# A change to a kernel

A Trainium2 kernel in Tile. Each change is traced through the code before it is run; then its result is given, and at the end why.

## The inputs

From the reference program:

~~~python
D_MODEL = 1024
BATCH = 1
SEQ = 128
DEPTH = 1
DEC_BATCH = 1
DEC_SEQ = 1024
PAST_LEN = 256
GRID_W = 64
N_HEADS_A = 4
HEAD_K = 128
HEAD_V = 128
D_A = N_HEADS_A * HEAD_V
CONV_K = 5
CHUNK = 64
N_GROUPS_B = 4
POOL_WINDOWS = (2, 4, 8, 16)
D_B = 512
GROUP_B = D_B // N_GROUPS_B
D_FF = 2816
N_MOD = 6
EPS = 1e-6
D_IN = 4 * D_A + 4 * N_HEADS_A + D_B + 2 * D_MODEL
kernel_name = "hybrid_deltanet_pool_diffusion_step"
_drawn_inputs = setup_inputs
def setup_inputs(seed: int = 0) -> dict:
    key = jax.random.key(seed)
    ks = jax.random.split(key, 24)
    f32 = jnp.float32
    def nrm(k, shape, scale):
        return jax.random.normal(k, shape, f32) * scale
    dt = jnp.exp(jax.random.uniform(ks[14], (DEPTH, 2, N_HEADS_A), f32, math.log(1e-3), math.log(1e-1)))
    return {
        'x_prompt': nrm(ks[0], (BATCH, SEQ, D_MODEL), 1.0),
        'x_sample': nrm(ks[1], (DEC_BATCH, DEC_SEQ, D_MODEL), 1.0),
        'state_delta': nrm(ks[2], (DEC_BATCH, DEPTH, 2, N_HEADS_A, HEAD_K, HEAD_V), HEAD_K ** -0.5),
        'c': nrm(ks[3], (DEC_BATCH, D_MODEL), 1.0),
        'c_ctx': nrm(ks[4], (D_MODEL,), 1.0),
        'w_mod': nrm(ks[5], (DEPTH, D_MODEL, N_MOD * D_MODEL), 0.5 * D_MODEL ** -0.5),
        'b_mod': nrm(ks[6], (DEPTH, N_MOD * D_MODEL), 0.01),
        'g_pre_mix': 1.0 + nrm(ks[7], (DEPTH, D_MODEL), 0.02),
        'g_post_mix': 1.0 + nrm(ks[8], (DEPTH, D_MODEL), 0.02),
        'g_pre_ffn': 1.0 + nrm(ks[9], (DEPTH, D_MODEL), 0.02),
        'g_post_ffn': 1.0 + nrm(ks[10], (DEPTH, D_MODEL), 0.02),
        'w_in': nrm(ks[11], (DEPTH, D_MODEL, D_IN), D_MODEL ** -0.5),
        'conv_w': nrm(ks[12], (DEPTH, CONV_K, 3 * D_A), CONV_K ** -0.5),
        'a_log': jnp.log(jax.random.uniform(ks[13], (DEPTH, 2, N_HEADS_A), f32, 1.0, 16.0)),
        'dt_bias': dt + jnp.log(-jnp.expm1(-dt)),
        'g_onorm': 1.0 + nrm(ks[15], (DEPTH, HEAD_V), 0.02),
        'w_a_proj': nrm(ks[16], (DEPTH, D_A, D_MODEL), D_A ** -0.5),
        'w_pool': nrm(ks[17], (DEPTH, N_GROUPS_B, GROUP_B, GROUP_B), GROUP_B ** -0.5),
        'pool_scale': 1.0 + nrm(ks[18], (DEPTH, D_B), 0.02),
        'w_b_proj': nrm(ks[19], (DEPTH, D_B, D_MODEL), D_B ** -0.5),
        'w_o': nrm(ks[20], (DEPTH, D_MODEL, D_MODEL), D_MODEL ** -0.5),
        'w_up': nrm(ks[21], (DEPTH, D_MODEL, 2 * D_FF), D_MODEL ** -0.5),
        'w_down': nrm(ks[22], (DEPTH, D_FF, D_MODEL), D_FF ** -0.5),
    }
def setup_inputs(seed=0):
    import zlib
    import numpy as np
    out = dict(_drawn_inputs(seed))
    spreads = {}
    factors = {'state_delta': 5.954,
     'b_mod': 2.935,
     'g_post_mix': 8.0,
     'g_pre_ffn': 22.248,
     'g_post_ffn': 32.565,
     'g_onorm': 37.376,
     'pool_scale': 25.844}
    for name, (base, spread) in spreads.items():
        noise = np.random.default_rng([zlib.crc32(name.encode()), seed]).standard_normal(out[name].shape)
        drawn = base * np.exp(spread * noise) if base else spread * noise
        out[name] = __import__('jax').numpy.asarray(drawn.astype(out[name].dtype))
    for name, factor in factors.items():
        out[name] = (out[name] * factor).astype(out[name].dtype)
    return out
~~~

## The kernel

This version passes the check below. Parts that the changes do not touch are left out, as marked.

~~~python
from collections import deque
from contextlib import ExitStack
import numpy as np
import concourse.bass as bass
import concourse.tile as tile
from concourse import mybir
from concourse._compat import with_exitstack
F32 = mybir.dt.float32
F32R = mybir.dt.float32r
AF = mybir.ActivationFunctionType
ALU = mybir.AluOpType
PSUM = bass.MemoryType.PSUM
DRAM = bass.MemoryType.DRAM
P = 128
# ... lines 15 to 18 left out
NT = T // P
CH = 384
# ... lines 21 to 66 left out
def hybrid_layer(ctx: ExitStack, tc: tile.TileContext, ins, outs, dbg=None):
    nc = tc.nc
    PE, DVE, ACT, POOL, SP = nc.tensor, nc.vector, nc.scalar, nc.gpsimd, nc.sync
# ... lines 70 to 96 left out
    def v3(ap, a, b, o=0):
        return ap[:, o:o + a * b].rearrange("p (a b) -> p a b", b=b)
    def bc_mid(ap, n):
        return ap.rearrange("p (o n) -> p o n", o=1).to_broadcast([ap.shape[0], n, ap.shape[1]])
    def bc_last(ap, n):
        return ap.rearrange("p (n o) -> p n o", o=1).to_broadcast([ap.shape[0], ap.shape[1], n])
# ... lines 103 to 105 left out
    lo_eng, w_dma = [DVE], [SP]
# ... lines 107 to 121 left out
    def w_split():
# ... lines 123 to 131 left out
        if n == P:
            v, t = (x[:, 0:w].rearrange("p (k n) -> p k n", k=8) for x, w in ((hi, 2 * P), (t, P)))
            ACT.activation(out=v[:, :, 0:16], in_=t, func=AF.Copy)
            lo_eng[0].tensor_tensor(out=v[:, :, 16:32], in0=t, in1=v[:, :, 0:16].bitcast(F32), op=ALU.subtract)
            wsplit[i] = (hi, lo)
            return
        ACT.activation(out=hi[:, 0:n], in_=t[:, 0:n], func=AF.Copy)
        lo_eng[0].tensor_tensor(out=lo[:, 0:n], in0=t[:, 0:n], in1=hi[:, 0:n].bitcast(F32), op=ALU.subtract)
# ... lines 140 to 152 left out
    def split(src, hi, lo, eng=DVE):
        ACT.activation(out=hi, in_=src, func=AF.Copy)
        eng.tensor_tensor(out=lo, in0=src, in1=hi.bitcast(F32), op=ALU.subtract)
    turn = [0]
    lo_alt = [DVE]
    def scaled(parts, src, hi, lo):
# ... lines 159 to 162 left out
        for a, b, scale, bias in parts:
            if odd:
                ACT.activation(out=t[:, a:b], in_=src[:, a:b], func=AF.Identity, scale=scale,
                               bias=bias if bias is not None else 0.0)
            elif bias is not None:
                DVE.tensor_scalar(out=t[:, a:b], in0=src[:, a:b], scalar1=scale, scalar2=bias, op0=ALU.mult, op1=ALU.add)
            else:
                DVE.tensor_scalar(out=t[:, a:b], in0=src[:, a:b], scalar1=scale, scalar2=None, op0=ALU.mult)
        def rest():
            ACT.activation(out=hi, in_=t, func=AF.Copy)
            eng = lo_alt[0] if odd else DVE
# ... lines 174 to 202 left out
    with tc.manual_schedule():
# ... lines 204 to 255 left out
        def wcol(src, off, nk, n=P):
            wq.append((src[:, :, off:off + n], (P, nk, n)))
# ... lines 258 to 298 left out
        pt = psd("cs")
        PE.transpose(pt[:, 0:16], csil, ident[0:16, 0:16])
        cT = const.tile([P, 8, 32], F32, name="cT")
        POOL.memset(cT, 0.0)
# ... lines 303 to 306 left out
        def vectors():
            pt = psd("vt")
            PE.transpose(pt[:, 0:nvec], vrow[0:nvec], ident[0:nvec, 0:nvec])
            ACT.copy(out=vcol, in_=pt[:, 0:nvec])
            PE.transpose(pt[:, P:P + 60], crw, ident[0:60, 0:60])
            ACT.copy(out=ccol, in_=pt[:, P:P + 60])
# ... lines 313 to 315 left out
        for t in pad:
            POOL.memset(t[:, 0:2], 0.0)
            POOL.memset(t[:, 130:132], 0.0)
            POOL.memset(t[:, 1156:1158], 0.0)
# ... lines 320 to 339 left out
        def mod_rows(v, part, g_name, slot_i):
# ... lines 341 to 343 left out
            for n in range(2):
                pm = psd("modr")
                PE.matmul(pm[0:2, :], cst[:, C_SEL:C_SEL + 2], part[:, n * 512:(n + 1) * 512], start=True, stop=True)
                cs = slice(n * 512, (n + 1) * 512)
                DVE.tensor_tensor(out=ga[:, cs], in0=pm[0:2, :], in1=ga[:, cs], op=ALU.add)
                DVE.tensor_tensor(out=ga[:, cs], in0=ga[:, cs], in1=gb[:, cs], op=ALU.mult)
# ... lines 350 to 415 left out
        def gemm(nk, act, evac, m=P, w=None, chunks=range(NCH)):
            hi, lo = w or w_get()
            for c in chunks:
                pt = psg()
                o = pt[0:m, 0:CH]
                for k in range(nk):
# ... lines 422 to 425 left out
                    PE.matmul(o, wl, a_hi, start=False, stop=(k == nk - 1))
# ... lines 427 to 436 left out
        def conv_task(dst, m):
# ... lines 438 to 440 left out
            def evac(c, o):
                if c == 0:
                    while old is not None and taps[old]:
                        bg.popleft()()
                    ACT.copy(out=pb[:, 2:130], in_=o[:, 0:128])
                    ACT.copy(out=pb[:, 132:388], in_=o[:, 128:384])
                else:
                    ACT.copy(out=pb[:, 4 + c * CH:4 + (c + 1) * CH], in_=o)
# ... lines 449 to 454 left out
            ACT.activation(out=dst[:, 0:n], in_=pb[:, 0:n], func=AF.Copy, scale=w[0])
# ... lines 456 to 499 left out
        def pool_ops(g, u):
# ... lines 501 to 510 left out
            for half in range(2):
                nr = GRID_H // 2
                a0 = T_CTX + half * nr * GRID_W
                va, vb = v3(t0, nr, LW), v3(t1, nr, LW)
                pads(va[:, :, 0:p], va[:, :, p + GRID_W:LW], out=va[:, :, p:p + GRID_W], in_=v3(u, nr, GRID_W, a0))
                yield
                yield from window_sum(va, vb, GRID_W, w, lambda t, a, b: t[:, :, a:b], v3(s, nr, GRID_W, a0))
            LH = GRID_H + w
            grid = v3(s, GRID_H, GRID_W, T_CTX)
            for half in range(2):
                ncol = GRID_W // 2
                va, vb = v3(t0, LH, ncol), v3(t1, LH, ncol)
                cs = slice(half * ncol, (half + 1) * ncol)
                if half == 0:
                    rc = slot(name="rc")
                    POOL.dma_start(out=rc[:, 0:T], in_=I["rc"][g:g + 1].to_broadcast([P, T]))
                pads(va[:, 0:p], va[:, p + GRID_H:LH], out=va[:, p:p + GRID_H, :], in_=grid[:, :, cs])
                yield
                yield from window_sum(va, vb, GRID_H, w, lambda t, a, b: t[:, a:b, :], grid[:, :, cs])
# ... lines 530 to 550 left out
        def u_task(g, early=None):
            u = slot(name="u")
            def evac(c, o):
                ACT.copy(out=u[:, c * CH:(c + 1) * CH], in_=o)
# ... lines 555 to 566 left out
        def ab_task():
            abt.append(slot(name="ab"))
            hl, _ = w_get()
            for c in range(NCH):
# ... lines 571 to 582 left out
                ACT.copy(out=abt[0][0:32, c * CH:(c + 1) * CH], in_=o)
        gcol = {}
        gc_d = dram.tile([72, P], F32, name="gc_d")
        def gate_prep(fill):
# ... lines 587 to 606 left out
            ACT.copy(out=ab, in_=both[:, 16:32])
# ... lines 608 to 610 left out
            DVE.tensor_tensor(out=w3(xa), in0=ab[:, 0:8, :], in1=bc_last(dtb, NT), op=ALU.add)
            ACT.activation(out=w3(beta), in_=ab[:, 8:16, :], func=AF.Sigmoid)
            DVE.scalar_tensor_tensor(out=ax, in0=xa, scalar=-1.0, in1=xa, op0=ALU.mult, op1=ALU.max)
            ACT.activation(out=e, in_=ax, func=AF.Exp, scale=-1.0)
# ... lines 615 to 627 left out
            DVE.tensor_tensor(out=w3(q), in0=w3(q), in1=bc_last(alg, NT), op=ALU.mult)
# ... lines 629 to 660 left out
        def decay(h, eng):
            D_next[h] = [slot(name="D") for _ in range(2)]
            for d in range(2):
                t = D_next[h][d]
                o = (d * 4 + h) * NT
                SP.dma_start(
                    out=v3(t, NT, P),
# ... lines 668 to 670 left out
            for d in range(2):
# ... lines 672 to 674 left out
                for c in range(0, NT, 3):
                    v = v3(t, 3, P, c * P)
                    eng.tensor_tensor(out=v, in0=v, in1=bc_last(gcol["gc"][:, o + c:o + c + 3], P), op=ALU.subtract)
# ... lines 678 to 683 left out
        def delta_head(h, fill, prev_final):
            def tk(t, c):
                o = tokpos(c * P)
                return t[:, o:o + P]
# ... lines 688 to 700 left out
            ssq = small([P, 16], "ssq", 2)
            kT = slot(name="kT")
            for c in range(NT):
                pt = psd("tr")
                PE.transpose(pt[:, 0:P], tk(kC, c), ident)
                PE.transpose(pt[:, 2 * P:3 * P], tk(qC, c), ident)
                DVE.tensor_copy(out=kT[:, c * P:(c + 1) * P], in_=pt[:, 0:P])
                j1 = small([P, P], "jk", 1)
                ACT.activation(out=j1, in_=pt[:, 0:P], func=AF.Square, accum_out=ssk[:, c:c + 1])
                j2 = small([P, P], "jk", 1)
                ACT.activation(out=j2, in_=pt[:, 2 * P:3 * P], func=AF.Square, accum_out=ssq[:, c:c + 1])
                fill(F_TR)
            ske = small([P, 16], "ske", 2)[:, 0:NT]
            sqe = small([P, 16], "sqe", 2)[:, 0:NT]
            rk = small([P, 16], "rk", 2)[:, 0:NT]
            DVE.tensor_scalar(out=ske, in0=ssk[:, 0:NT], scalar1=EPS, scalar2=None, op0=ALU.add)
            DVE.tensor_scalar(out=sqe, in0=ssq[:, 0:NT], scalar1=EPS, scalar2=None, op0=ALU.add)
            DVE.reciprocal(out=rk, in_=ske)
            bp, bn, bl = [], [], []
            for d in range(2):
                b1 = small([P, 16], f"bp{d}", 2)[:, 0:NT]
                b2 = small([P, 16], f"bn{d}", 2)[:, 0:NT]
                b3 = small([P, 16], f"bl{d}", 2)[:, 0:NT]
                DVE.tensor_tensor(out=b1, in0=gcs("beta", d), in1=rk, op=ALU.mult)
                DVE.tensor_scalar(out=b2, in0=b1, scalar1=-1.0, scalar2=None, op0=ALU.mult)
                DVE.tensor_tensor(out=b3, in0=b1, in1=gcs("edl", d), op=ALU.mult)
                bp.append(b1)
                bn.append(b2)
                bl.append(b3)
            W = [slot(name="W") for _ in range(2)]
            for c in range(NT):
                pt = psd("gk")
                PE.matmul(pt[:, 0:P], tk(kC, c), tk(kC, c), start=True, stop=True)
                PE.matmul(pt[:, P:2 * P], tk(kC, c), tk(qC, c), start=True, stop=True)
                fill(F_GK)
                cs = slice(c * P, (c + 1) * P)
                for d in range(2):
                    DVE.scalar_tensor_tensor(out=W[d][:, cs], in0=pt[:, 0:P], scalar=bn[d][:, c:c + 1],
                                             in1=IN[d][:, cs], op0=ALU.mult, op1=ALU.mult)
                for d in range(2):
                    DVE.tensor_tensor(out=IN[d][:, cs], in0=pt[:, P:2 * P], in1=IN[d][:, cs], op=ALU.mult)
            Wv = [v3(w, NT, P) for w in W]
            WD = slot(name="WD")
            WDv = WD[:, 0:2 * NT * 32].rearrange("p (d c s) -> p d c s", d=2, c=NT)
            for b in range(4):
                bs = slice(32 * b, 32 * b + 32)
                DVE.transpose(out=WDv[bs, 0], in_=Wv[0][bs, :, bs])
                ACT.copy(out=WDv[bs, 1], in_=Wv[1][bs, :, bs])
            for d in range(2):
                SP.dma_start(out=sw_d[d].rearrange("c b r s -> (b r) c s"), in_=WDv[:, d])
            WB, XB = slot(name="WB"), slot(name="XB")
            SP.dma_start(out=XB[0:72, 0:1024], in_=I["eye32"])
            SP.dma_start(out=WB[0:72, 0:1024], in_=sw_d.rearrange("d c b r s -> (d c b) (r s)"))
            nk = sqrt_cols(ske, NT, False)
            nq = sqrt_cols(sqe, NT, True)
            DVE.tensor_scalar(out=nq, in0=nq, scalar1=SCALE, scalar2=None, op0=ALU.mult)
            next(prev_final, None)
            fill(F_D1 * 0.4)
            pop(4)
            fill(F_D1 * 0.6)
            vT = slot(name="vT")
            wb = WB[0:72, 0:1024].rearrange("p (r s) -> p r s", s=32)
            xb = XB[0:72, 0:1024].rearrange("p (r c) -> p r c", c=32)
            tt = WD
            for s in range(31):
                n, m = 31 - s, s + 1
                o = tt[0:72, 0:n * m].rearrange("p (r c) -> p r c", c=m)
                DVE.tensor_tensor(out=o, in0=wb[:, s + 1:32, s:s + 1].to_broadcast([72, n, m]),
                                  in1=xb[:, s:s + 1, 0:m].to_broadcast([72, n, m]), op=ALU.mult)
                DVE.tensor_tensor(out=xb[:, s + 1:32, 0:m], in0=xb[:, s + 1:32, 0:m], in1=o, op=ALU.add)
                fill(F_SUB)
                if s == 8:
                    next(prev_final, None)
                    until(f"v{h}")
                    flush_bg()
                    silu_pending()
                    vC = qkvC.pop(h)[2]
                if s in (14, 16, 18):
                    c = 3 * (s // 2 - 7)
                    cs = slice(c * P, (c + 3) * P)
# ... lines 781 to 789 stand in the diff
            for d in range(2):
                POOL.memset(X[d][:, 0:T], 0.0)
            XT64 = slot(name="XT64")
            XT = v3(XT64, NT, 64)
            POOL.memset(XT64[:, 0:NT * 64], 0.0)
            XS = slot(name="XS")
            XDv = [v3(XS, NT, 32, d * NT * 32) for d in range(2)]
            XTbv, QTv = v3(XS, NT, 32, 2 * NT * 32), v3(XS, NT, 32, 3 * NT * 32)
            silu_pending(1)
            for d in range(2):
                SP.dma_start(out=XDv[d], in_=sx_d[d].rearrange("c b r s -> (b r) c s"))
            for b in range(4):
                bs = slice(32 * b, 32 * b + 32)
                SP.dma_start(out=Xv[1][bs, :, bs], in_=sx_d[1, :, b].rearrange("c r s -> r c s"))
            for b in range(2):
                bs = slice(32 * b, 32 * b + 32)
                SP.dma_start(out=XT[bs, :, bs], in_=sx_d[0, :, b].rearrange("c r s -> r c s"))
            pop(4)
            fill(F_D2)
            silu_pending(1)
            DVE.transpose(out=XTbv, in_=XDv[1])
            for b in range(4):
                bs = slice(32 * b, 32 * b + 32)
                DVE.transpose(out=Xv[0][bs, :, bs], in_=XDv[0][bs])
            for b in range(2):
                bs = slice(32 * b, 32 * b + 32)
                b2 = slice(64 + 32 * b, 96 + 32 * b)
                ACT.copy(out=XT[b2, :, bs], in_=XTbv[b2])
            fill(1000)
            l1a = psd("l1a")
            lv = v3(l1a, NT, 32)
            for c in range(NT):
                for p_, q_ in ((0, 1), (2, 3)):
                    pp, qq = slice(32 * p_, 32 * p_ + 32), slice(32 * q_, 32 * q_ + 32)
                    PE.matmul(lv[pp, c], Wv[1][qq, c, pp], XTbv[qq, c], start=True, stop=True,
                              tile_position=(32 * q_, 32 * p_))
                    PE.matmul(lv[qq, c], Wv[0][pp, c, qq], XDv[0][pp, c], start=True, stop=True,
                              tile_position=(32 * p_, 32 * q_))
                if c % 3 == 2:
                    fill(F_L1)
            DVE.tensor_copy(out=QTv, in_=lv)
            fill(F_M)
            l1b, l1c = psd("l1b"), psd("l1c")
            lb, lc = v3(l1b, NT, 32), v3(l1c, NT, 32)
            for c in range(NT):
                for p_, q_ in ((0, 1), (2, 3)):
                    pp, qq = slice(32 * p_, 32 * p_ + 32), slice(32 * q_, 32 * q_ + 32)
                    PE.matmul(lb[qq, c], QTv[pp, c], Xv[1][pp, c, pp], start=True, stop=True,
                              tile_position=(32 * p_, 32 * q_))
                    PE.matmul(lb[pp, c], QTv[qq, c], Xv[0][qq, c, qq], start=True, stop=True,
                              tile_position=(32 * q_, 32 * p_))
                PE.matmul(lc[64:96, c], Xv[1][64:96, c, 64:96], QTv[64:96, c], start=True, stop=True,
                          tile_position=(64, 64))
                PE.matmul(lc[32:64, c], Xv[0][32:64, c, 32:64], QTv[32:64, c], start=True, stop=True,
                          tile_position=(32, 32))
                if c % 3 == 2:
                    fill(F_L1)
            DVE.tensor_copy(out=XT[64:96, :, 32:64], in_=lc[64:96])
            ACT.copy(out=XT[32:64, :, 0:32], in_=lc[32:64])
            ACT.copy(out=Xv[1][32:64, :, 0:32], in_=lb[32:64])
            DVE.tensor_copy(out=Xv[0][64:96, :, 96:128], in_=lb[64:96])
            ACT.copy(out=Xv[1][96:128, :, 64:96], in_=lb[96:128])
            DVE.tensor_copy(out=Xv[0][0:32, :, 32:64], in_=lb[0:32])
            fill(F_M)
            lo_, hi_ = slice(0, 64), slice(64, 128)
            Q2v = v3(XT64, NT, 64, NT * 64)
            parts = ((0, 5), (5, 9))
            for c0, c1 in parts:
                l2 = v3(psd("l2a"), 8, 64)
                for c in range(c0, c1):
                    PE.matmul(l2[lo_, c - c0], Wv[1][hi_, c, lo_], XT[hi_, c], start=True, stop=True,
                              tile_position=(64, 0))
                    PE.matmul(l2[hi_, c - c0], Wv[0][lo_, c, hi_], XT[lo_, c], start=True, stop=True,
                              tile_position=(0, 64))
                    if c in (2, 6):
                        fill(F_L2)
                DVE.tensor_copy(out=Q2v[:, c0:c1], in_=l2[:, 0:c1 - c0])
                fill(F_M)
            for c0, c1 in parts:
                l2 = v3(psd("l2b"), 8, 64)
# ... lines 870 to 876 left out
                ACT.copy(out=Xv[1][hi_, c0:c1, lo_], in_=l2[hi_, 0:c1 - c0])
                DVE.tensor_copy(out=Xv[0][lo_, c0:c1, hi_], in_=l2[lo_, 0:c1 - c0])
                fill(F_M)
            if h == 0:
# ... lines 881 to 885 left out
                dump("vT", vT[:, 0:T])
                dump("kT", kT[:, 0:T])
                dump("nk", nk)
# ... lines 889 to 895 left out
            def late_o():
# ... lines 897 to 903 left out
                for d in range(2):
# ... lines 905 to 910 left out
                    else:
                        DVE.tensor_tensor(out=o, in0=half(p5, d), in1=o, op=ALU.add)
                        if part[d] is not None:
                            POOL.tensor_tensor(out=o, in0=o, in1=part[d], op=ALU.add)
# ... lines 915 to 922 left out
            def step(cf, cb):
# ... lines 924 to 926 left out
                if not first:
                    p1, p4 = psd("p1"), psd("p4")
                    for d in range(2):
                        PE.matmul(half(p1, d), tk(kC, cc[d]), S[d], start=True, stop=True)
                    for d in range(2):
                        c = cc[d]
                        r[d] = small([P, P], "rr", 3)
                        DVE.scalar_tensor_tensor(out=r[d], in0=half(p1, d), scalar=gcs("negc", d, c),
                                                 in1=vT[:, c * P:(c + 1) * P], op0=ALU.mult, op1=ALU.add)
                    for d in range(2):
                        PE.matmul(half(p4, d), tk(qC, cc[d]), S[d], start=True, stop=True)
                    fill(F_S1)
                else:
                    r = [vT[:, 0:P]] * 2
# ... lines 941 to 951 left out
                for d in range(2):
                    c = cc[d]
                    v1[d] = small([P, P], "v1", 4)
                    ACT.activation(out=v1[d], in_=half(p2, d), func=AF.Copy, scale=bp[d][:, c:c + 1])
                    if not first:
                        part[d] = small([P, P], "ou", 4)
                        ACT.activation(out=part[d], in_=half(p4, d), func=AF.Copy, scale=gcs("egc", d, c))
# ... lines 959 to 980 left out
            dk = decay(h + 1, POOL) if h + 1 < H else iter(())
# ... lines 982 to 989 left out
            def final():
# ... lines 991 to 996 left out
                if h < H - 1:
                    POOL.tensor_tensor(out=v3(oa, NT, P), in0=v3(oa, NT, P), in1=bc_last(ro, P), op=ALU.mult)
# ... lines 999 to 1002 left out
                for c in range(NCH):
                    pt = psd("oT")
                    if h == H - 1:
                        o3 = v3(oa, 3, P, c * CH)
                        DVE.tensor_tensor(out=o3, in0=o3, in1=bc_last(ro[:, 3 * c:3 * c + 3], P), op=ALU.mult)
# ... lines 1008 to 1012 left out
                    if h == H - 1:
                        cs = slice(c * CH, (c + 1) * CH)
                        split(ya[:, cs], ya_hi[h][:, cs], ya_lo[h][:, cs])
# ... lines 1016 to 1037 left out
        def pool_proj():
# ... lines 1039 to 1043 left out
            for g in GORD:
# ... lines 1045 to 1047 left out
                for c in range(NCH):
                    cs = slice(c * CH, (c + 1) * CH)
                    pt = psg()
                    wh, wl = hi[:, g * P:(g + 1) * P], lo[:, g * P:(g + 1) * P]
                    PE.matmul(pt[:, 0:CH], wh, dh[:, cs], start=True, stop=False)
                    PE.matmul(pt[:, 0:CH], wh, dl[:, cs], start=False, stop=False)
                    PE.matmul(pt[:, 0:CH], wl, dh[:, cs], start=False, stop=True)
                    scaled([(0, CH, vc("pool_scale", g), None)], pt[:, 0:CH], yh[:, cs], yl[:, cs])()
# ... lines 1056 to 1058 left out
        def yb_task(m):
            t = slot(name="sg")
            def evac(c, o):
                ACT.copy(out=t[:, c * CH:(c + 1) * CH], in_=o)
            yield from gemm(4, yb_at, evac)
            SP.dma_start(out=mb_d[m], in_=t[:, 0:T])
        def gb_task(m):
            t = slot(name="sg")
            POOL.dma_start(out=t[:, 0:T], in_=mb_d[m])
            def evac(c, o):
                cs = slice(c * CH, (c + 1) * CH)
                ACT.activation(out=o, in_=o, func=AF.Sigmoid)
                DVE.tensor_tensor(out=t[:, cs], in0=o, in1=t[:, cs], op=ALU.mult)
            yield from gemm(8, h_at, evac)
            POOL.dma_start(out=mb_d[m], in_=t[:, 0:T])
            dump(f"mb{m}", t[:, 0:T])
        def ga_task(m):
            s = slot(name="sga")
            def evac(c, o):
                ACT.activation(out=s[:, c * CH:(c + 1) * CH], in_=o, func=AF.Sigmoid)
            yield from gemm(8, h_at, evac)
            ACT.dma_start(out=sg_d[m], in_=s[:, 0:T])
        pre_t = {}
        def pre_load(m):
            if m < 8:
                pre_t[m] = slot(name="mbl"), slot(name="sgl")
                SP.dma_start(out=pre_t[m][0][:, 0:T], in_=mb_d[m])
                SP.dma_start(out=pre_t[m][1][:, 0:T], in_=sg_d[m])
        def pre_task(m):
            if m == 0:
                pre_load(0)
            pre_load(m + 1)
            mb, sg = pre_t[m]
            def evac(c, o):
                cs = slice(c * CH, (c + 1) * CH)
                t = small([P, CH], "sp", 4)
                DVE.tensor_tensor(out=t, in0=o, in1=sg[:, cs], op=ALU.mult)
                POOL.tensor_tensor(out=mb[:, cs], in0=t, in1=mb[:, cs], op=ALU.add)
            yield from gemm(3, ya_at, evac)
        MODS = [(v, n) for v in (2, 4, 3, 5) for n in range(2)]
        mod_q = deque()
        mod_i = [0]
        mod_part = []
        mod_late = []
        mod_buf = []
        def mod_ahead():
            tiles = mod_buf.pop() if mod_buf else [slot(name="wm") for _ in range(4)]
            mod_q.append(mod_load(*MODS[mod_i[0]], tiles))
            mod_i[0] += 1
        def mod_end():
            while mod_late:
                mod_late.pop()()
        def mod_step():
            v, n = MODS[mod_i[0] - len(mod_q)]
            if n == 0:
                mod_part.append(slot(name="part"))
            mod_buf.append(mod_q.popleft())
            mod_half(mod_part[0], n, mod_buf[-1])
            if n == 0:
                return
            part = mod_part.pop()
            def end():
                if v == 2:
                    mod_rows(2, part, "g_post_mix", 0)
                elif v == 4:
                    mod_cols(4, part, A2)
                    make_A(A2, "g_pre_ffn")
                elif v == 3:
                    mod_cols(3, part, B2)
                else:
                    mod_rows(5, part, "g_post_ffn", 1)
            mod_late.append(end)
        def with_mod(task, ahead=True):
            yield from task
            mod_end()
            mod_step()
            if ahead:
                mod_ahead()
            else:
                mod_buf.clear()
            yield 3000
        def mark(name):
            done.add(name)
            return
            yield
        done = set()
        def gemm_stream():
            mod_ahead()
            yield from u_task(GORD[0], early[0])
            yield from u_task(GORD[1], early[1])
            for g in GORD[2:]:
# ... lines 1150 to 1156 stand in the diff
            for m in range(8):
                yield from yb_task(m)
            yield from mark("yb")
            for h in range(H):
                yield from z_task(h)
                yield from mark(f"z{h}")
                for i, (kind, m) in enumerate(GATES[h]):
                    if i == N_FIRST and h + 1 < H:
                        yield from qkv_tasks(h + 1)
                    if m == 7 and kind == "a":
                        for k in range(H - 1):
                            ya_load(k)
                    yield from (ga_task if kind == "a" else gb_task)(m)
            flush_bg()
            for m in range(8):
                yield from pre_task(m)
            yield from mark("end")
        stream = gemm_stream()
        debt = [0.0]
        stopped = [None]
        def fill(ns):
            debt[0] += ns
            while debt[0] > 0 and "end" not in done:
                if stopped[0] in done:
                    debt[0] = 0.0
                    return
                x = next(stream, None)
                if x is None:
                    break
                debt[0] -= x
        def until(name):
            while name not in done:
                next(stream, None)
        early = []
        def norm_k(k, c, pt=None):
            if c == 0:
                h_hi.append(slot(F32R, "hh"))
                h_lo.append(slot(F32R, "hl"))
            norm_mod(pt or norm_T(xt[c], k), c, A1, B1, k, *h_at(k, c))
        def early_mm(k, c, tiles=slice(0, 2)):
            a_hi, a_lo = h_at(k, c)
            for (hi, lo), acc in early[tiles]:
                if c < len(acc):
                    wh, wl = hi[:, k * P:(k + 1) * P], lo[:, k * P:(k + 1) * P]
                    PE.matmul(acc[c], wh, a_hi, start=(k == 0), stop=False)
                    PE.matmul(acc[c], wh, a_lo, start=False, stop=False)
                    PE.matmul(acc[c], wl, a_hi, start=False, stop=(k == 7))
        units = [(k, c) for c in range(2) for k in range(2)] + [(k, c) for c in range(2) for k in range(2, 4)]
        units += [(k, 2) for k in range(4)] + [(k, c) for s in range(2, 4) for c in range(NCH) for k in (2 * s, 2 * s + 1)]
        lag = 3
        def early_step(i):
            norm_k(*units[i])
            if i >= lag:
                early_mm(*units[i - lag], slice(0, 1) if i - lag < 4 else slice(0, 2))
        vectors()
        run(x_norm(0))
        mods = [mod_slice(s) for s in range(4)]
        next(mods[0])
        first = [norm_T(xt[0], k) for k in range(2)]
        next(mods[0])
        early.append((w_get(), [psg()[:, 0:CH] for _ in range(3)]))
        for k in range(2):
            norm_k(k, 0, first[k])
        run(x_norm(1))
        next(mods[1])
        for i in (2, 3):
            early_step(i)
        next(mods[1])
        early.append((w_get(), [psd()[:, 0:CH] for _ in range(2)]))
        norm = x_norm(2)
        for i in range(4, 8):
            early_step(i)
            early_mm(*units[i - 4], slice(1, 2))
            next(norm)
        for i in range(8, len(units)):
            if i in (9, 14):
                next(mods[2 if i == 9 else 3])
            early_step(i)
            if i in (10, 15):
                next(mods[2 if i == 10 else 3])
# ... lines 1237 to 1243 stand in the diff
        gate_prep(fill)
        dk = decay(0, DVE)
        next(dk)
        flush_bg()
        for _ in range(3):
            silu_pending(1)
            fill(2500)
        for _ in dk:
            fill(1500)
        until("yb")
        bg_n[:] = 0, 0
        yb_hi = yb_lo = None
        w_dma[0] = ACT
        final = iter(())
        for h in range(H):
            if h:
                until(f"k{h}")
            flush_bg()
            silu_pending()
            final = delta_head(h, lambda ns, f=FH[h]: fill(ns * f), final)
            if h + 1 < H:
                until(f"z{h}")
        until("z3")
        next(final)
        lo_eng[0], w_dma[0] = DVE, SP
        sg_t = {}
        mh = [[None] * 3 for _ in range(NCH)]
        ml = [[None] * 3 for _ in range(NCH)]
        def merge(c, wa):
            ah, al = ya_at(H - 1, c)
            later = deque()
            for m in range(8):
                g = m // 3
                ks = slice((m % 3) * CH, (m % 3 + 1) * CH)
                ws = slice(m * P, (m + 1) * P)
                mb, sg = (x[:, c * CH:(c + 1) * CH] for x in pre_t[m])
                if m % 3 == 0:
                    mh[c][g], ml[c][g] = slot(F32R, "mh"), slot(F32R, "ml")
                o = (psd if c else psg)("pa")[:, 0:CH]
                PE.matmul(o, wa[0][:, ws], ah, start=True, stop=False)
                PE.matmul(o, wa[0][:, ws], al, start=False, stop=False)
                PE.matmul(o, wa[1][:, ws], ah, start=False, stop=True)
                DVE.tensor_tensor(out=sg, in0=o, in1=sg, op=ALU.mult)
                (DVE if c == 0 and m % 2 else POOL).tensor_tensor(out=mb, in0=sg, in1=mb, op=ALU.add)
                if c == NCH - 1:
                    del pre_t[m]
                later.append((mb, mh[c][g][:, ks], ml[c][g][:, ks]))
                if len(later) > 2:
                    split(*later.popleft())
                yield 490
            while later:
                split(*later.popleft())
                yield 490
        war = slot(name="wr")
        SP.dma_start(out=war[:, 0:D], in_=w_a[:, 3])
        fill(F_E1)
        wa = slot(F32R, "wah"), slot(F32R, "wal")
        split(war[:, 0:D], wa[0][:, 0:D], wa[1][:, 0:D])
        next(final, None)
        flush_bg()
        for m, _ in enumerate(merge(0, wa)):
            fill(F_E3)
            if m == 3:
                until("end")
        G1 = []
        for cond in range(2):
            s = slot(name="G1")
            SP.dma_start(out=s[:, 0:D], in_=grow_d[cond:cond + 1, :].to_broadcast([P, D]))
            G1.append(s)
        og_t, xr_t = {}, {}
        kept = {}
        def o_gemm(c, tail=None):
            for half in range(2):
                acc = [psg("o") if half == 0 else psd("o") for _ in range(3)]
                for i4 in range(4):
                    n, kp = O_ORD[c][4 * half + i4]
                    whi, wlo = kept.pop((n, kp), None) or w_get()
                    if half and i4 > 1 and c < NCH - 1:
                        kept[n, kp] = whi, wlo
                    if tail:
# ... lines 1324 to 1352 left out
        def modulate(pt, c, k, out):
            turn[0] += 1
            for a, b, cond in [(0, P, 0), (P, CH, 1)] if c == 0 else [(0, CH, 1)]:
                A, B = A2[:, cond, k:k + 1], B2[:, cond, k:k + 1]
                if c == 1 or turn[0] % 2:
                    ACT.activation(out=out[:, a:b], in_=pt[:, a:b], func=AF.Identity, scale=A, bias=B)
# ... lines 1359 to 1388 left out
        def h3_at(k):
            cs = slice((k % 3) * CH, (k % 3 + 1) * CH)
            return h3h[k // 3][:, cs], h3l[k // 3][:, cs]
        def o_norm(c):
# ... lines 1393 to 1412 left out
            for i in range(3):
                if c:
                    ACT.activation(out=og[i][:, 0:D], in_=og[i][:, 0:D], func=AF.Copy, scale=rs2[:, i:i + 1])
# ... lines 1416 to 1446 left out
        def weave(main, other, scale=1.0):
            for t in other:
                t *= scale
# ... lines 1450 to 1461 left out
        def up_load(u):
            if u < NFF:
                off = (u % 2) * 2816 + (u // 2) * 2 * P
                wr[u] = [slot(name="wr") for _ in range(2)]
                for j in range(2):
                    SP.dma_start(out=v3(wr[u][j], 4, 2 * P), in_=w_up[:, 4 * j:4 * j + 4, off:off + 2 * P])
# ... lines 1468 to 1484 left out
        def w_block(u, b):
            j, i = int(b[1]) - 1, int(b[0]) - 1
            return v3(wr[u][j], 4, 2 * P)[:, :, i * P:(i + 1) * P]
        dn_pool.close()
        more = ctx.enter_context(tc.tile_pool(name="more", bufs=1))
        def plan_first():
            s = slot(name="hs")
            hi, lo = (more.tile([P, 1024], F32R, tag="fr", bufs=2, name=f"u0{t}") for t in "hl")
            for i, (u, o) in enumerate(plan[0][1]):
                a, b, op = SUMS[o]
                DVE.tensor_tensor(out=v3(s, 4, P, 512 * i), in0=w_block(u, a), in1=w_block(u, b), op=op)
# ... lines 1496 to 1498 left out
        def plan_sums(j, eng=POOL):
# ... lines 1500 to 1502 left out
            for i, (u, o) in enumerate(plan[j][1]):
                if o in SUMS:
                    a, b, op = SUMS[o]
                    eng.tensor_tensor(out=v3(s, 4, P, 512 * i), in0=w_block(u, a), in1=w_block(u, b), op=op)
            sums_t[j] = s
        def plan_split(j):
# ... lines 1509 to 1516 left out
            else:
                for i, (u, o) in enumerate(ops):
                    src = v3(sums_t[j], 4, P, 512 * i) if o in SUMS else w_block(u, o)
                    split(src, v3(hi, 4, P, 512 * i), v3(lo, 4, P, 512 * i))
# ... lines 1521 to 1526 left out
        def down_ops(j, x, y):
            s, t = slot(name="fs"), slot(name="fs")
            hs, h0, h1 = slice(0, 1024), slice(0, 512), slice(512, 1024)
            POOL.tensor_tensor(out=s[:, hs], in0=x[:, hs], in1=y[:, hs], op=ALU.add)
            POOL.tensor_tensor(out=t[:, h0], in0=x[:, h0], in1=y[:, h1], op=ALU.add)
            POOL.tensor_tensor(out=t[:, h1], in0=x[:, h1], in1=x[:, h0], op=ALU.subtract)
            POOL.tensor_tensor(out=y[:, h0], in0=y[:, h0], in1=y[:, h1], op=ALU.subtract)
            def store():
                for i, (src, n) in enumerate(((s, 2), (t, 2), (y, 2), (x, 1))):
                    SP.dma_start(out=fo_d[j, 2 * i:2 * i + n].rearrange("i p n -> p i n"), in_=v3(src, n, 512))
# ... lines 1537 to 1539 left out
        def up_unit(u, tiles, n):
# ... lines 1541 to 1568 left out
            def use(i, o):
                if i in (1, 5, 2):
                    key = {1: (1, 1), 5: (0, 1), 2: (1, 0)}[i]
                    blk[key] = part(*key)
                    ACT.copy(out=blk[key], in_=o)
                    if i == 2:
                        blk[0, 0] = part(0, 0)
                        add(blk[0, 0], blk[1, 1], blk[0, 1], ALU.subtract, POOL)
                        add(blk[1, 1], blk[1, 1], blk[1, 0], ALU.subtract, POOL)
# ... lines 1578 to 1593 left out
                for key in [k for k, n in left.items() if n == 0]:
                    del left[key]
                    out(*key, blk[key], DVE if key[0] == key[1] else POOL)
# ... lines 1597 to 1654 left out
        def wd_load(f, half):
            if f not in wd_t:
                wd_t[f] = slot(name="wd")
            cs = slice(half * 512, (half + 1) * 512)
            SP.dma_start(out=wd_t[f][:, cs], in_=w_dn[f * P:(f + 1) * P, cs])
# ... lines 1660 to 1699 left out
        def f_load(key):
# ... lines 1701 to 1703 left out
            if key[0] == "c":
                _, i, j = key
                n = min(3, NJ - j)
                SP.dma_start(out=v3(t, 3, P)[:, 0:n], in_=f8_d[2 * j + (i == 5):2 * (j + n - 1) + (i == 5) + 1:2].rearrange(
                    "f p n -> p f n"))
            elif n == 2 and key[0][0] == key[1][0]:
                (i, j), v = key[0], v3(t, 2, 512)
# ... lines 1711 to 1729 left out
        def fin_ss(t, n):
            cs = slice(n * 512, (n + 1) * 512)
            sumsq(ct[t][:, cs], stat[:, 3 * (1 - n), t:t + 1])
            DVE.tensor_tensor(out=ct[t][:, cs], in0=ct[t][:, cs], in1=G2[0 if t == 0 else 1][:, cs], op=ALU.mult)
# ... lines 1734 to 1743 left out
        def gather(i, p, o):
# ... lines 1745 to 1750 left out
            if i < 4:
                ACT.copy(out=c21 if i == 2 else c11 if i == 1 else c12, in_=o)
# ... lines 1753 to 1760 left out
        def fin_last(p):
# ... lines 1762 to 1767 left out
            ACT.activation(out=s, in_=stat[:, 3, p:p + 1], func=AF.Sqrt, scale=1.0 / D, bias=q)
# ... lines 1769 to 1775 left out
            for n, src in enumerate((y, ct[p][:, 512:D])):
                cs = slice(n * 512, (n + 1) * 512)
                DVE.scalar_tensor_tensor(out=ct[p][:, cs], in0=src, scalar=r, in1=xr[:, cs], op0=ALU.mult,
                                         op1=ALU.add)
                SP.dma_start(out=dst[:, cs], in_=ct[p][:, cs])
# ... lines 1781 to 1856 left out
        def plain(key):
# ... lines 1858 to 1868 left out
            if j == NJ - 1:
                if i == 2:
                    ct[8] = slot(name="acc")
                for n in range(2):
                    c = ct[8][:, n * 512:(n + 1) * 512]
                    if i == 2:
                        ACT.copy(out=c, in_=b[n])
# ... lines 1876 to 1985 left out
    data = {name: np.ascontiguousarray(inputs[name]) for name in _INS}
# ... lines 1987 to 1998 left out
~~~

## The check

Each version is built for the chip and then run in the instruction-level simulator with its race detector on. The run must end, and the outputs must be finite and agree with the reference within bounds. A version can fail by a data race, a semaphore race, a deadlock, NaN or inf, wrong values, a read of memory that it has not written, or a refusal by the build. The simulator fills memory that was never written with NaN and refuses most reads of bytes that still belong to an earlier tile. Tile gives a tile its slot at its first write; tiles of one tag take their slots in the order in which the code first writes them, while other ready work may be reordered; a deadlock over slots is found when the kernel is built. The race detector takes semaphore waits and drains, with what follows from them, as order. Queue order serves between TensorE's matmuls and transposes, except in the row-tile case below; on another engine it does not order a compute instruction's write after an earlier compute instruction's read, whatever the distance. It also counts as data races, when nothing orders them, two engines on one PSUM bank and 32-partition quadrant, reads included; two matmuls from different row tiles of one tiling mode into one bank and quadrant; and two Pool instructions in which different Q7 cores both read or both write the same 16 partitions, the cores being counted from each operand's start partition. A wait on an engine's compute instruction covers its earlier compute instructions. Most reads of SBUF or PSUM bytes last written under another tensor's name are refused, padding included.

## Change 1, to the kernel above

~~~diff
--- before.py
+++ after.py
@@ -781,9 +781,9 @@
                     pt = psd("tv")
                     for i in range(3):
                         PE.transpose(pt[:, i * P:(i + 1) * P], tk(vC, c + i), ident)
-                    ACT.copy(out=vT[:, cs], in_=pt[:, 0:CH])
-                    POOL.tensor_tensor(out=v3(vT, 3, P, c * P), in0=v3(vT, 3, P, c * P), in1=bc_last(nk[:, c:c + 3], P),
-                                       op=ALU.mult)
+                    for i in range(3):
+                        ACT.activation(out=tk(vT, c + i), in_=pt[:, i * P:(i + 1) * P], func=AF.Copy,
+                                       scale=nk[:, c + i:c + i + 1])
             SP.dma_start(out=sx_d.rearrange("d c b r s -> (d c b) (r s)"), in_=XB[0:72, 0:1024])
             X = [slot(name="X") for _ in range(2)]
             Xv = [v3(x, NT, P) for x in X]
@@ -1150,7 +1150,6 @@
                 yield from with_mod(u_task(g))
             yield from with_mod(ab_task())
             yield from qkv_tasks(0, lambda t, j: with_mod(t, j < 2))
-            lo_eng[0] = POOL
             yield from mark("qkv0")
             yield from pool_proj()
             mod_end()
@@ -1237,7 +1236,6 @@
         norm_end()
         for i in range(len(units) - lag, len(units)):
             early_mm(*units[i])
-        lo_alt[0] = POOL
         xt = None
         until("qkv0")
         fill(4000)
~~~

### Trace

1. Hunk one, inside the `s in (14, 16, 18)` branch of `delta_head`, removes one ACT copy of `pt[:, 0:CH]` into `vT[:, cs]` and the POOL multiply in place by `nk`. It adds three ACT activations per visit, from `pt[:, i * P:(i + 1) * P]` into `tk(vT, c + i)` with scale `nk[:, c + i:c + i + 1]`. It touches the `tv` PSUM tile, the `vT` slot and `nk`. Hunk two drops `lo_eng[0] = POOL` in `gemm_stream`. Hunk three drops `lo_alt[0] = POOL` before `until("qkv0")`. No tag, PSUM tile or shape is added.

2. Operands of the new activation. `pt` is PSUM, read as fp32 by ScalarE; the output is SBUF. The scale is a `[128, 1]` per-partition operand; the Trainium skill (ScalarE: Activation LUTs) states that ACTIVATE computes func(scale * in + bias) and takes such pointer operands. After the transpose the partition is the token, and `nk` is per token and chunk, so the arithmetic equals the removed multiply. `nk = sqrt_cols(ske, NT, False)` is issued before the `for s in range(31)` loop, so it exists at s = 14. Legality closes here.

3. Destination address: which columns does `tk(vT, c + i)` name? `o = tokpos(c * P)` and `return t[:, o:o + P]`. The body of `tokpos` is in left-out lines. The printed users of `tk` are `kC`, `qC` and `vC`, the convolution outputs, whose layout the printed lines fix.

4. That layout: the conv evacuation writes `pb[:, 2:130]` from tokens 0..127, `pb[:, 132:388]` from tokens 128..383, and for later chunks `pb[:, 4 + c * CH:...]`. The pads are `0:2`, `130:132` and `1156:1158`. The conv starts with `dst[:, 0:n]` from `pb[:, 0:n]` scaled by `w[0]`, so output column j takes taps j..j+4, centred on `pb` column j + 2. A context token t has its centre at t + 2 and lands at column t. A sample token t has its centre at t + 4 and lands at column t + 2. For the transposes `tk(kC, c)` and `tk(vC, c + i)` to pick the right tokens, `tokpos(0)` is 0, `tokpos(128)` is 130, `tokpos(256)` is 258, and `tokpos(1024)` is 1026.

5. Running the writes. s = 14 gives c = 0: columns 0:128, 130:258, 258:386. s = 16 gives c = 3: 386:514, 514:642, 642:770. s = 18 gives c = 6: 770:898, 898:1026, 1026:1154. Columns 128 and 129 of `vT` are never written. The old code wrote `cs = slice(c * P, (c + 3) * P)`, that is 0:384, 384:768, 768:1152, with no gap.

6. Who reads `vT`? In `step`: `r = [vT[:, 0:P]] * 2` on the first step, columns 0:128, all written. On later steps `in1=vT[:, c * P:(c + 1) * P]` with c = `cc[d]`. For c = 1 this is 128:256. Does any other printed line write columns 128 and 129? `vT = slot(name="vT")` is followed only by the branch in hunk one; no memset of `vT` is printed. So the DVE `scalar_tensor_tensor` for chunk 1 reads two columns that this tile never received. The slot comes from the shared `slot` helper, so the bytes are either an earlier tile's or untouched; both are refused.

7. Other chunks. c = 2 reads 256:384, where columns 256 and 257 hold the last two columns of chunk 1 and the rest is chunk 2 displaced by two. c = 8 reads 1024:1152, all written but displaced. Every sample chunk would therefore carry wrong values as well, though the refused read stops the run before any comparison. Whether chunk 1 is visited first or later among the non-first steps depends on the left-out order, but all nine chunks have to be visited for the outputs.

8. Hunks two and three. `lo_eng` and `lo_alt` start as `[DVE]`, and the printed readers simply take element 0. The low-part subtractions move from POOL to DVE: `tensor_tensor` with SBUF operands in the weight split, and `eng` in `rest`. The operands are unchanged in shape and legal on VectorE. Tile generates the waits, and no wait written by hand leaves with the removed lines. This is a change of load only.

9. The ACT writes into `vT` against the former POOL pass: both `pt` reads and the `vT` writes are tracked by tile accesses, and the removed POOL read-modify-write needs no replacement wait. No race appears here.

10. Weighing: the destination was built with a helper for the padded conv layout while the readers use the compact layout. The unwritten columns 128 and 129 are met at chunk 1 of head 0 on every schedule, ahead of the displaced values, which could only show at the end. The forecast is a refused read of unwritten or stale bytes in `vT`.

Verdict before the run: it reads memory that it has not written, or goes out of bounds (chance of passing: 3 in 100).

### Result

The version read memory that it had not written, or went out of bounds.

~~~text
RuntimeError: Attempt to read data for sbuf tensor vT343_2446 (id: 300) accessed memory that's potentially conflicting with
  - ybl202_1514 (line 84, id: 184)
~~~

## Trying a fix

Steps 3 to 6 found this fault. The tensor `vT343_2446` is the `vT` slot of `delta_head`, and `ybl202_1514` is an earlier tile whose bytes remain where `tk(vT, c + i)` leaves columns 128 and 129 unwritten. The destination has to be the compact column range that `step` reads.

~~~diff
--- before.py
+++ after.py
@@ -783,5 +783,5 @@
                         PE.transpose(pt[:, i * P:(i + 1) * P], tk(vC, c + i), ident)
                     for i in range(3):
-                        ACT.activation(out=tk(vT, c + i), in_=pt[:, i * P:(i + 1) * P], func=AF.Copy,
+                        ACT.activation(out=vT[:, (c + i) * P:(c + i + 1) * P], in_=pt[:, i * P:(i + 1) * P], func=AF.Copy,
                                        scale=nk[:, c + i:c + i + 1])
             SP.dma_start(out=sx_d.rearrange("d c b r s -> (d c b) (r s)"), in_=XB[0:72, 0:1024])
~~~

The nine activations now write columns 0:1152 of `vT` without a gap, each chunk where `step` reads it, and the scale by `nk` equals the removed multiply. No tile, tag or bank is added. What remains is that the low-part subtractions stay on DVE, which shifts the order of work; a second fault hidden by the refused read is possible but unlikely, since Tile sets the waits. Chance of passing: 90 in 100.

The patched version passed the check.

The run confirms that the compact destination closes the gap and that the outputs agree with the reference; the patched version was not run on a chip. The patch cures the fault and gives up nothing: the scale by `nk` and both moves to DVE stay, though no run tested those hunks alone. The try leans on step 4's inference about `tokpos`, whose body is left out.

## Why change 1 failed

The deciding rule comes from the stated check: most reads of SBUF or PSUM bytes last written under another tensor's name are refused. Before the change, the ACT copy into `vT[:, cs]` wrote the compact columns in three adjoining ranges, so every range that `step` reads was written. By the code's arithmetic a chip would be harmed: stale values in two columns of chunk 1 and chunks 1 to 8 displaced by two columns (not run).

The trace in hindsight. Steps 4 to 6 decided it: the layout worked out from the `pb` offsets, the nine column ranges, and the compact reads set against them. The body of `tokpos` is left out, so step 4 inferred it from the convolution; the refused read of `vT` agrees with the inference. Step 6 left open whether the gap held an earlier tile's bytes or untouched ones; the message settles it as an earlier tile's. The failing run stopped before any comparison could show the displaced values of step 7, and the patched version writes each chunk where its reader looks. That version keeps the scale operand of step 2 and the move to DVE of step 8, and it passed with both.

To carry over. When a copy is split into per-chunk writes that borrow an indexing helper, check that the helper's layout is the destination's: list the written columns and set them against each reader's slice.
